# A change to a kernel

A Trainium2 kernel in raw Bass. Each change is traced through the code before it is run; then its result is given, and at the end why.

## The inputs

From the reference program:

~~~python
D_MODEL = 1024
BATCH = 1
SEQ = 256
DEPTH = 2
HEAD_DIM = 64
N_MIX_HEADS = 12
SWA_KV_HEADS = 3
SWA_WINDOW = 128
DIL_GROUPS = ((128, 1), (512, 4), (2048, 16))
DIL_HEADS = 4
MAX_DIL = 16
N_MEM = 256
MEM_HEADS = 4
BLOCK = 128
N_BUCKETS = 32
MAX_DISTANCE = 2048
D_FF = 3584
N_EXPERTS = 8
TOP_K = 2
EPS = 1e-5
NEG = -1e30
SWA_IN = N_MIX_HEADS * HEAD_DIM + 2 * SWA_KV_HEADS * HEAD_DIM + MEM_HEADS * HEAD_DIM
DIL_IN = len(DIL_GROUPS) * 3 * DIL_HEADS * HEAD_DIM + MEM_HEADS * HEAD_DIM
SWA_CAT = N_MIX_HEADS * HEAD_DIM + MEM_HEADS * HEAD_DIM
DIL_CAT = DIL_HEADS * HEAD_DIM + MEM_HEADS * HEAD_DIM
kernel_name = "hybrid_swa_sink_dilated_moe_trunk"
_drawn_inputs = setup_inputs
def setup_inputs(seed: int = 0) -> dict:
    key = jax.random.key(seed)
    ks = iter(jax.random.split(key, 32))
    f32 = jnp.float32
    n_even, n_odd = (DEPTH + 1) // 2, DEPTH // 2
    def nrm(shape, scale):
        return jax.random.normal(next(ks), shape, f32) * scale
    def gain(shape):
        return 1.0 + nrm(shape, 0.02)
    d = D_MODEL
    return {
        "x": nrm((BATCH, SEQ, d), 1.0),
        "mem": nrm((BATCH, N_MEM, d), 1.0),
        "rel_bias_table": nrm((N_BUCKETS, N_MIX_HEADS), 0.2),
        "mem_norm": gain((d,)),
        "norm_mix": gain((DEPTH, d)),
        "norm_ffn": gain((DEPTH, d)),
        "final_norm": gain((d,)),
        "swa_w_in": nrm((n_even, d, SWA_IN), d ** -0.5),
        "swa_sinks": nrm((n_even, N_MIX_HEADS), 0.5),
        "swa_w_mem_kv": nrm((n_even, d, 2 * MEM_HEADS * HEAD_DIM), d ** -0.5),
        "swa_w_out": nrm((n_even, SWA_CAT, d), SWA_CAT ** -0.5),
        "dil_w_in": nrm((n_odd, d, DIL_IN), d ** -0.5),
        "dil_w_mem_kv": nrm((n_odd, d, 2 * MEM_HEADS * HEAD_DIM), d ** -0.5),
        "dil_w_out": nrm((n_odd, DIL_CAT, d), DIL_CAT ** -0.5),
        "ffn_gate": nrm((n_even, d, D_FF), d ** -0.5),
        "ffn_up": nrm((n_even, d, D_FF), d ** -0.5),
        "ffn_down": nrm((n_even, D_FF, d), D_FF ** -0.5),
        "router": nrm((n_odd, d, N_EXPERTS), d ** -0.5),
        "moe_gate": nrm((n_odd, N_EXPERTS, d, D_FF), d ** -0.5),
        "moe_up": nrm((n_odd, N_EXPERTS, d, D_FF), d ** -0.5),
        "moe_down": nrm((n_odd, N_EXPERTS, D_FF, d), D_FF ** -0.5),
    }
def setup_inputs(seed=0):
    import zlib
    import numpy as np
    out = dict(_drawn_inputs(seed))
    spreads = {}
    factors = {'mem_norm': 6.672,
     'norm_mix': 5.164,
     'final_norm': 7.513,
     'swa_sinks': 6.37,
     'norm_ffn': 3.579}
    for name, (base, spread) in spreads.items():
        noise = np.random.default_rng([zlib.crc32(name.encode()), seed]).standard_normal(out[name].shape)
        drawn = base * np.exp(spread * noise) if base else spread * noise
        out[name] = __import__('jax').numpy.asarray(drawn.astype(out[name].dtype))
    for name, factor in factors.items():
        out[name] = (out[name] * factor).astype(out[name].dtype)
    return out
~~~

## The kernel

This version passes the check below. Parts that the changes do not touch are left out, as marked.

~~~python
from contextlib import ExitStack
import numpy as np
import concourse.bass as bass
from concourse import mybir
F32 = mybir.dt.float32
F32R = mybir.dt.float32r
I32 = mybir.dt.int32
ACT = mybir.ActivationFunctionType
ALU = mybir.AluOpType
AX = mybir.AxisListType
P = 128
D = 1024
# ... lines 13 to 16 left out
FCH = 512
STEPS = DFF // FCH
FT = FCH // P
# ... lines 20 to 33 left out
HALF = P // 2
# ... lines 35 to 44 left out
FFN_UNITS = STEPS * 6
PAIR_UNITS = 2 * FFN_UNITS
ROUNDS = PAIR_UNITS // RAW
def plan_units():
    first, n, ffn = [], 0, None
    for name, _, rows, _ in CHUNKS:
        if name == "di" and ffn is None:
            ffn, n = n, n + FFN_UNITS
        first.append(n)
        n += rows // 4
    return first, ffn, n
FIRST, FFN0, MOE0 = plan_units()
# ... lines 57 to 69 left out
def shape_constants():
# ... lines 71 to 84 left out
    c[:, 5 * P + 97:5 * P + 105] = [P, HALF] * PAIRS
# ... lines 86 to 109 left out
def wait(eng, sem, value):
    if not isinstance(value, int) or value > 0:
        eng.wait_ge(sem, value)
def free(ap, *dims):
    return bass.AP(ap.tensor, ap.offset, [list(ap.ap[0])] + [list(d) for d in dims])
def trunk(nc, x, mem, rel_bias_table, mem_norm, norm_mix, norm_ffn, final_norm, swa_w_in, swa_sinks,
# ... lines 116 to 127 left out
    with ctx:
        def sb(name, shape, dt=F32, scope=ctx):
            return scope.enter_context(nc.sbuf_tensor(name, shape, dt))
        def sem(name):
            return ctx.enter_context(nc.semaphore(name))
# ... lines 133 to 150 left out
        ident, anti, before, ones, iota1 = (mats[:, i * P:(i + 1) * P] for i in range(5))
# ... lines 152 to 163 left out
        with ExitStack() as glu:
            thi = sb("thi", [P, FT, SEQ], F32R, scope=glu)
            tlo = sb("tlo", [P, FT, SEQ], F32R, scope=glu)
# ... lines 167 to 174 left out
            small_h = sb("small_h", [P, 2, FT * HALF], scope=glu)
            put = sb("put", [P, 2, SEQ], F32R, scope=glu)
            gate = sb("gate", [P, 2], scope=glu)
            both_halves = sb("both_halves", [P, HALF], scope=glu)
# ... lines 179 to 191 left out
        ps = ctx.enter_context(nc.psum_tensor("ps", [P, 8, 512], F32))
        x_in, ident_in, const_in, out_done = sem("x_in"), sem("ident_in"), sem("const_in"), sem("out_done")
        first_in, first_hi, first_lo = sem("first_in"), sem("first_hi"), sem("first_lo")
        mem_in = [sem("mem_in0"), sem("mem_in1")]
        onehot_in, table_in, sink_in, rw_in = sem("onehot_in"), sem("table_in"), sem("sink_in"), sem("rw_in")
        gain_in, x_gain_in = [sem("gain_in0"), sem("gain_in1")], sem("x_gain_in")
        mem_gain_in, mem_gain_turned, mem_gain_ready = (
            sem("mem_gain_in"), sem("mem_gain_turned"), sem("mem_gain_ready"))
        eps_set, warm_set = sem("eps_set"), sem("warm_set")
        raw_full = [sem(f"raw_full{i}") for i in range(RAW)]
        hi_ready, lo_ready, units_done = sem("hi_ready"), sem("lo_ready"), sem("units_done")
        table_one, rows_mm, rows_sb, rows_out, bias_in = (
            sem("table_one"), sem("rows_mm"), sem("rows_sb"), sem("rows_out"), sem("bias_in"))
        sq_done, std_done, rstd_done, hn_done = sem("sq_done"), sem("std_done"), sem("rstd_done"), sem("hn_done")
        tr_done, xhi_ready, xlo_ready = sem("tr_done"), sem("xhi_ready"), sem("xlo_ready")
        chunk_done, ev_act, ev_dve, y0_done = sem("chunk_done"), sem("ev_act"), sem("ev_dve"), sem("y0_done")
        qkT_done, qk_ready, s_done, nmr_done, nm_ready = (
            sem("qkT_done"), sem("qk_ready"), sem("s_done"), sem("nmr_done"), sem("nm_ready"))
        p_ready, pT_done, pT_ready, o_done, o_out = (
            sem("p_ready"), sem("pT_done"), sem("pT_ready"), sem("o_done"), sem("o_out"))
        fexp_in, fexp_out, cat_done = sem("fexp_in"), sem("fexp_out"), sem("cat_done")
        dve_chain = sem("dve_chain")
        g_done, silu_ready, act_ready, t_done, thi_ready, tlo_ready = (
            sem("g_done"), sem("silu_ready"), sem("act_ready"), sem("t_done"), sem("thi_ready"), sem("tlo_ready"))
        zero_set, ffn_added = sem("zero_set"), sem("ffn_added")
        xtf_ready, logit_done, top_in, top_exp, rank_in, rank_done, comb_ready, table_ready = (
            sem("xtf_ready"), sem("logit_done"), sem("top_in"), sem("top_exp"), sem("rank_in"), sem("rank_done"),
            sem("comb_ready"), sem("table_ready"))
        nhi_ready, nlo_ready = sem("nhi_ready"), sem("nlo_ready")
        pick_ready, gx_done, put_done, gxhi, gxlo, put_now = (
            sem("pick_ready"), sem("gx_done"), sem("put_done"), sem("gxhi"), sem("gxlo"), sem("put_now"))
# ... lines 223 to 228 stand in the diff
        part_sq, part_ms = sem("part_sq"), sem("part_ms")
        block = ctx.enter_context(nc.Block())
        items = [[], []]
        for i in range(NH):
            items[0].append((i * HD, 768 + i // 4 * HD, 960 + i // 4 * HD))
            base = i // 4 * 768 + i % 4 * HD
            items[1].append((base, base + 256, base + 512))
        for m in range(MH):
            items[0].append((1152 + m * HD, m * HD, 256 + m * HD))
            items[1].append((2304 + m * HD, m * HD, 256 + m * HD))
# ... lines 239 to 242 left out
        B_UA, B_GA, B_UB, B_GB = 0, 2, 1, 3
# ... lines 244 to 257 left out
            return [(t * n + i, i) for i in range(n)]
        def part(x3, half, t):
            return x3[:, 4 * half:4 * half + 4, t * P:(t + 1) * P]
        def four(bank):
            return ps[:, bank, :].rearrange("p (k t) -> p k t", k=4)
        def turned(parity):
            half = slice(parity * P, (parity + 1) * P)
            return thi[:, :, half], tlo[:, :, half]
        def turned_last(t):
            tile = slice(t * P, (t + 1) * P)
# ... lines 268 to 275 stand in the diff
            return (act_h, silu)[part][:, 1, :].rearrange("p (k t) -> p k t", k=FT)
        def pair_unit(pair, i):
            return MOE0 + PAIR_UNITS * pair + i + 1
        def two(bank):
            return ps[:, bank, :].rearrange("p (k t) -> p k t", k=2)
        K2 = SWA_IN
        def keys_twice(t):
            dst = free(proj[:, t, K2:K2 + 1], (2 * HD, 3), (HD, 2), (1, HD))
            col = 768 - CHUNKS[C_SI + 1][3]
            return dst, free(ps[:, 4 + 2 * ((C_SI + 1) % 2) + t, col:col + 1], (HD, 3), (0, 2), (1, HD))
# ... lines 286 to 291 left out
        def _(sp):
# ... lines 293 to 333 left out
            def load_steps(pair, a, b):
# ... lines 335 to 342 left out
                load_two(MOE0 + PAIR_UNITS - 4, r, moe_out, a + 2 * STEPS - 2)
                load_two(MOE0 + PAIR_UNITS - 2, r, moe_out, b + 2 * STEPS - 2)
# ... lines 345 to 397 left out
        def _(act):
# ... lines 399 to 402 left out
            def cut(c, rounds):
                act.wait_ge(raw_full[c % RAW], 16 * uses(c, rounds))
                wait(act, units_done, c + RAW * rounds - HIS + 1)
                act.activation(whi[:, c % HIS, 0:span(c)], raw[:, c % RAW, 0:span(c)], ACT.Copy).then_inc(hi_ready, 1)
            def cut_upto(n):
                while nxt[0] < n:
                    cut(nxt[0], 0)
                    nxt[0] += 1
            def preload(func):
                column = 48 + preloads[0]
                preloads[0] += 1
                act.activation(stats[:, column:column + 1], ident[:, 0:1], func)
# ... lines 415 to 426 left out
            def xT_hi(op, t):
# ... lines 428 to 433 left out
                for b, half in token_banks(op, t):
                    act.wait_ge(tr_done, TR0[op] + b + 1)
                    act.activation(part(xhi, half, t), four(b), ACT.Copy).then_inc(xhi_ready, 1)
            def mem_hi(half):
                for t in range(TILES):
                    b = 2 * t + half
                    act.wait_ge(tr_done, TR0[T_MEM] + b + 1)
                    for j in range(4):
                        kt = 4 * half + j
                        last = act.activation(xhi[:, kt, t * P:(t + 1) * P], ps[:, b, j * P:(j + 1) * P], ACT.Copy,
                                              scale=mem_gain[:, kt:kt + 1])
                    last.then_inc(xhi_ready, 1)
            def chunk_out(c, dst):
# ... lines 447 to 450 left out
                if c == C_SI + 1:
                    act.activation(*keys_twice(0), ACT.Copy, scale=rstd[:, 2 * k:2 * k + 1])
                act.activation(dst, ps[:, chunk_bank(c, 0), 0:CHUNKS[c][1]], ACT.Copy, scale=rstd[:, 2 * k:2 * k + 1])\
                    .then_inc(ev_act, 1)
            def attention(layer):
                base = ITEMS * layer
                for n in range(ITEMS + 1):
                    if n < ITEMS and n % 2 == 0:
# ... lines 459 to 461 left out
                        act.activation(qk[:, pair % 2, :], ps[:, 0, :], ACT.Copy).then_inc(qk_ready, 1)
                    if n >= 1:
                        i = n - 1
                        bank = score_bank(i)
# ... lines 466 to 469 left out
                        for qb, (a, b) in enumerate([(0, w0), (w0, w0 + SEQ)]):
                            scores = probs[:, i % 3, a:b] if i < NH else ps[:, bank, a:b]
# ... lines 472 to 478 left out
            def glu_silu(t, ev, signal, value, scale=1.0):
                act.wait_ge(signal, value)
                act.activation(silu[:, t, :], ps[:, B_G[t], :], ACT.Silu, scale=scale).then_inc(silu_ready, 1)
            def glu_thi(t, ev, unit, dst):
                act.wait_ge(t_done, ev + 1)
                wait(act, units_done, unit)
                act.activation(dst, ps[:, B_G[t], :].rearrange("p (k t) -> p k t", k=FT), ACT.Copy)\
# ... lines 486 to 489 left out
            act.activation(mem_gain, ps[:, 4, 0:KT], ACT.Copy).then_inc(mem_gain_ready, 1)
            act.wait_ge(mem_gain_ready, 1)
            mem_hi(0)
            for j in range(4):
# ... lines 494 to 497 left out
                act.activation(whi[:, 0, j * 512:(j + 1) * 512], raw[:, 0, j * 512:(j + 1) * 512], ACT.Copy)\
# ... lines 499 to 514 left out
            for layer in range(2):
                act.wait_ge(rows_mm, layer + 1)
                act.activation(rows[:, layer, :], ps[0:NH, 4 + layer, 0:RLEN], ACT.Copy, scale=8.0).then_inc(rows_sb, 1)
# ... lines 518 to 535 left out
            preload(ACT.Silu)
            for i in range(4):
                cut(FFN0 + 2 + i, 0)
# ... lines 539 to 543 left out
            def dense_step(s, odd, last=False):
                for i in range(4):
                    cut(FFN0 + 6 * odd + i, s - odd)
                glu_silu(0, s * TILES, g_done, s + 1, rstd[:, 4:5])
                glu_silu(1, s * TILES + 1, units_done, s * 6 + FFN0 + 2, rstd[:, 5:6])
                for i in range(2):
                    cut(FFN0 + 6 * odd + 4 + i, s - odd)
# ... lines 551 to 580 left out
            def route_turned(t):
                for b, half in token_banks(T_ROUTE, t):
                    act.wait_ge(tr_done, TR0[T_ROUTE] + b + 1)
                    act.activation(part(xtf, half, t), four(b), ACT.Copy).then_inc(xtf_ready, 1)
            def n_hi(t):
                act.wait_ge(hn_done, normed(4, t))
                act.activation(nhi[:, t, :], hn[:, t, :], ACT.Copy).then_inc(nhi_ready, 1)
# ... lines 588 to 598 left out
            preload(ACT.Silu)
            def gather_hi(pair):
                for b in range(4):
                    act.wait_ge(gx_done, 4 * pair + b + 1)
                    act.activation(xhi[:, 2 * b:2 * b + 2, 0:P + HALF], two(B_X[b])[:, :, 0:P + HALF], ACT.Copy)\
                        .then_inc(gxhi, 1)
            def put_out(pair):
                act.wait_ge(put_done, pair + 1)
                act.activation(put[:, :, :].rearrange("p o t -> p (o t)"), ps[:, B_PUT, :], ACT.Copy).then_inc(put_now, 1)
                act.activation(gate[:, :], ps[:, B_GATE, 0:2], ACT.Copy).then_inc(put_now, 1)
            def y_hi(odd, b):
                dst = (yhi, yhi_b)[odd]
                act.activation(dst[:, b * 512:(b + 1) * 512], ps[:, B_Y[odd][b], :], ACT.Copy, scale=gate[:, odd:odd + 1])\
                    .then_inc(yhi_ready, 1)
            def large_silu(pair, s, unit):
                act.wait_ge(units_done, unit)
                act.activation(silu[:, 0, :], ps[:, B_GA, :], ACT.Silu).then_inc(silu_a, 1)
            def large_thi(pair, s):
                act.wait_ge(turned_a, STEPS * pair + s + 1)
                act.activation(thi[:, :, 0:P], ps[:, B_GA, :].rearrange("p (k t) -> p k t", k=FT), ACT.Copy)\
                    .then_inc(thi_a, 1)
# ... lines 620 to 628 stand in the diff
            def experts(pair, first=False, final=False):
                r = ROUNDS * pair
                if not first:
                    act.wait_ge(units_done, pair_unit(pair - 1, PAIR_UNITS - 3))
                    for b in range(2):
                        y_hi(0, b)
                    cut(MOE0 + 1, r)
                    cut(MOE0 + 2, r)
                    act.wait_ge(units_done, pair_unit(pair - 1, PAIR_UNITS - 1))
                    for b in range(2):
                        y_hi(1, b)
                for i in range(3, 7):
                    cut(MOE0 + i, r)
                large_silu(pair, 0, pair_unit(pair, 3))
                for i in range(7, 9):
                    cut(MOE0 + i, r)
                large_thi(pair, 0)
                sums_of(0, pair_unit(pair, 5))
                put_out(pair)
                cut(MOE0 + 9, r)
                sums_of(1, pair_unit(pair, 7))
# ... lines 650 to 655 stand in the diff
                        cut(c + i, rs)
                    small_thi(pair, s - 1)
                    for i in range(5, 7):
                        cut(c + i, rs)
                    sums_of(0, unit + 3)
                    for i in range(7, 9):
                        cut(c + i, rs)
                    large_silu(pair, s, unit + 5)
                    for i in range(9, 11):
                        cut(c + i, rs)
                    sums_of(1, unit + 7)
                    for i in range(11, 13):
# ... lines 668 to 673 stand in the diff
                small_thi(pair, STEPS - 1)
                if not final:
                    cut(MOE0 + PAIR_UNITS, r)
                    gather_hi(pair + 1)
            gather_hi(0)
            experts(0, first=True)
            act.wait_ge(pairs_ready, 1)
            middle = act.value_load(jobs_i[0:1, 0:1], min_val=PAIRS - 2, max_val=2 * PAIRS - 2)
            with act.Fori(0, middle) as k:
                experts(k + 1)
            experts(middle + 1, final=True)
            preload(ACT.Sqrt)
            act.wait_ge(units_done, pair_unit(middle + 1, PAIR_UNITS - 3))
# ... lines 687 to 690 left out
            act.wait_ge(units_done, pair_unit(middle + 1, PAIR_UNITS - 1))
# ... lines 692 to 704 left out
        def _(dve):
# ... lines 706 to 711 left out
            def cut(c, rounds):
                dve.wait_ge(hi_ready, c + RAW * rounds + 1)
                wait(dve, units_done, c + RAW * rounds - LOS + 1)
                n = span(c)
                dve.tensor_tensor(wlo[:, c % LOS, 0:n], raw[:, c % RAW, 0:n], whi[:, c % HIS, 0:n].bitcast(F32),
                                  ALU.subtract).then_inc(lo_ready, 1)
            def cut_upto(n):
                while nxt[0] < n:
                    cut(nxt[0], 0)
# ... lines 721 to 726 left out
            def gained(k, t, src, signal, value):
                dve.wait_ge(signal, value)
                wait_gain(k)
                dve.tensor_tensor(hn[:, t, :], src[:, t, :], gain[:, k % 2, :], ALU.mult).then_inc(hn_done, 1)
# ... lines 731 to 733 left out
            def norm(k, t, src):
# ... lines 735 to 737 left out
                dve.scalar_tensor_tensor(hn[:, t, :], src[:, t, :], rstd[:, 2 * k + t:2 * k + t + 1],
                                         gain[:, k % 2, :], ALU.mult, ALU.mult).then_inc(hn_done, 1)
            def xT_lo(op, t):
                for b, half in token_banks(op, t):
                    dve.wait_ge(xhi_ready, TR0[op] + b + 1)
                    dve.tensor_tensor(part(xlo, half, t), four(b), part(xhi, half, t).bitcast(F32), ALU.subtract)\
                        .then_inc(xlo_ready, 1)
            def mem_lo(half):
                dve.wait_ge(mem_gain_ready, 1)
                for t in range(TILES):
                    b = 2 * t + half
                    dve.wait_ge(xhi_ready, TILES * half + t + 1)
                    for j in range(4):
                        kt = 4 * half + j
                        cols = slice(t * P, (t + 1) * P)
                        last = dve.scalar_tensor_tensor(xlo[:, kt, cols], ps[:, b, j * P:(j + 1) * P],
                                                        mem_gain[:, kt:kt + 1], xhi[:, kt, cols].bitcast(F32),
                                                        ALU.mult, ALU.subtract)
                    last.then_inc(xlo_ready, 1)
            def chunk_out(c, dst):
# ... lines 758 to 762 left out
                if c == C_SI + 1:
                    dve.tensor_scalar(*keys_twice(1), own, None, ALU.mult)
                dve.tensor_scalar(dst, ps[:, chunk_bank(c, 1), 0:CHUNKS[c][1]], own, None, ALU.mult).then_inc(ev_dve, 1)
            def chunk_add(c, t):
# ... lines 767 to 771 left out
                dve.tensor_tensor(h[:, t, cols], h[:, t, cols], ps[:, chunk_bank(c, t), :], ALU.add)\
# ... lines 773 to 776 left out
            def attention(layer, factors, weights):
                base = ITEMS * layer
                for n in range(1, ITEMS + 3):
                    i = n - 1
                    if i < ITEMS:
                        dve.wait_ge(s_done, base + i + 1)
                        bank = score_bank(i)
# ... lines 784 to 788 left out
                        for qb, (a, b) in enumerate([(0, w0), (w0, w0 + SEQ)]):
                            most = sm[:, 16 * qb + i:16 * qb + i + 1]
                            if i < NH:
                                last = dve.tensor_tensor_reduce(probs[:, i % 3, a:b], ps[:, bank, a:b],
                                                                bias[:, i, SEQ - (b - a):SEQ], 1.0, LOWEST,
                                                                ALU.add, ALU.max, most)
                            else:
                                last = dve.tensor_reduce(most, ps[:, bank, a:b], AX.X, ALU.max)
                            last.then_inc(nmr_done, 1)
                        dve.wait_ge(nmr_done, 2 * (base + i + 1))
                        dve.tensor_scalar(free(sm[:, 32 + i:33 + i], (16, 2)), free(sm[:, i:i + 1], (16, 2)), -0.125,
                                          None, ALU.mult).then_inc(nm_ready, 1)
# ... lines 801 to 815 left out
            def memory_out(layer, t, dst):
                dve.wait_ge(o_done, 4 * (4 * layer + 4))
                dve.tensor_tensor(dst.rearrange("p (i d) -> p i d", i=MH),
                                  ps[:, 7, t * SEQ:(t + 1) * SEQ].rearrange("p (i d) -> p i d", i=MH),
                                  free(sm[:, 108 + 16 * t:109 + 16 * t], (1, MH), (0, HD)), ALU.mult)\
                    .then_inc(cat_done, 1)
            def factors0():
# ... lines 823 to 827 left out
                link(dve.tensor_scalar(sm[:, 256:268], sm[:, 496:508], -1.0, None, ALU.mult))
# ... lines 829 to 831 left out
            def weights0():
# ... lines 833 to 836 left out
                link(dve.tensor_tensor(tmp, f, den[:, :, 0:NH], ALU.mult))
                link(dve.tensor_tensor(tmp, tmp, es, ALU.add))
                link(dve.reciprocal(tmp, tmp))
                link(dve.tensor_tensor(wts[:, :, 0:NH], f, tmp, ALU.mult))
# ... lines 841 to 848 left out
            def weights1():
# ... lines 850 to 853 left out
                link(dve.tensor_tensor(sm[:, 200:224].rearrange("p (q i) -> p q i", q=2),
                                       sm[:, 128:152].rearrange("p (q i) -> p q i", q=2), den[:, :, 0:NH], ALU.mult))
                link(dve.tensor_tensor(tot, tmp[:, :, 0, :], tmp[:, :, 1, :], ALU.add))
                link(dve.tensor_tensor(tot, tot, tmp[:, :, 2, :], ALU.add))
                link(dve.reciprocal(tot, tot))
                for g in range(3):
                    last = dve.tensor_tensor(wts[:, :, 4 * g:4 * g + 4], f[:, :, g, :], tot, ALU.mult)
                link(last)
            def glu_scaled(t, ev):
                dve.wait_ge(silu_ready, ev + 1)
                dve.scalar_tensor_tensor(act_h[:, t, :], ps[:, B_U[t], :], rstd[:, 4 + t:5 + t], silu[:, t, :], ALU.mult,
                                         ALU.mult).then_inc(act_ready, 1)
            def glu_mul(t, ev):
                dve.wait_ge(silu_ready, ev + 1)
                dve.tensor_tensor(act_h[:, t, :], ps[:, B_U[t], :], silu[:, t, :], ALU.mult).then_inc(act_ready, 1)
            def glu_tlo(t, ev, both):
                hi, lo = both
                dve.wait_ge(thi_ready, ev + 1)
                dve.tensor_tensor(lo, ps[:, B_G[t], :].rearrange("p (k t) -> p k t", k=FT), hi.bitcast(F32),
# ... lines 873 to 903 left out
            for t in range(TILES):
                dve.tensor_tensor(hn[:, t, 0:NH * HD].rearrange("p (i d) -> p i d", i=NH), oraw[:, t, 0:NH, :],
                                  free(sm[:, 96 + 16 * t:97 + 16 * t], (1, NH), (0, HD)), ALU.mult)
# ... lines 907 to 923 left out
            for i in range(4):
                cut(FFN0 + 2 + i, 0)
# ... lines 926 to 930 left out
            def dense_step(s, odd, last=False):
                for i in range(4):
                    cut(FFN0 + 6 * odd + i, s - odd)
                for t in range(TILES):
                    glu_scaled(t, s * TILES + t)
                for i in range(2):
                    cut(FFN0 + 6 * odd + 4 + i, s - odd)
# ... lines 938 to 946 left out
            def ffn_add(t):
# ... lines 948 to 951 left out
                for b in range(2):
                    dve.tensor_tensor(h[:, t, b * 512:(b + 1) * 512], h[:, t, b * 512:(b + 1) * 512],
                                      ps[:, B_Y[t][b], :], ALU.add).then_inc(ffn_added, 1)
# ... lines 955 to 966 left out
            for t in range(TILES):
                link(dve.tensor_tensor(oraw[:, t, 0:NH, :], oraw[:, t, 0:NH, :],
                                       free(sm[:, 96 + 16 * t:97 + 16 * t], (1, NH), (0, HD)), ALU.mult))
                o = oraw[:, t, :, :].rearrange("p i d -> p (i d)")
                link(dve.tensor_tensor(hn[:, t, 0:256], o[:, 0:256], o[:, 256:512], ALU.add))
                dve.tensor_tensor(hn[:, t, 0:256], hn[:, t, 0:256], o[:, 512:NH * HD], ALU.add)
# ... lines 973 to 983 left out
            dve.tensor_tensor(both_halves[:, :], ident[:, 0:HALF], ident[:, HALF:P], ALU.add).then_inc(halves_set, 1)
# ... lines 985 to 1002 left out
            link(dve.tensor_tensor(eq.rearrange("p (t c) -> p t c", t=2), eq.rearrange("p (t c) -> p t c", t=2),
                                   free(tri[:, 0:1], (0, 2), (1, 64)), ALU.mult))
            link(dve.tensor_tensor(gt, gt, eq, ALU.add))
            dve.tensor_reduce(top, l3, AX.X, ALU.max)
            link(dve.tensor_reduce(rank, gt.rearrange("p (t f) -> p t f", f=NE), AX.X, ALU.add))
# ... lines 1008 to 1020 left out
            link(dve.scalar_tensor_tensor(rt[:, 368:384], ps[:, B_RANK, 0:16], 1.0, sel, ALU.add, ALU.mult))
            dve.wait_ge(rank_done, 2)
            dve.tensor_copy(counts, ps[:, B_RANK + 2, 0:NE])
            link(dve.tensor_tensor(ordered, ps[:, B_RANK + 2, 0:NE], tie_break, ALU.add))
            link(dve.tensor_tensor(less.rearrange("p (e f) -> p e f", f=NE), free(ordered[:, 0:1], (0, NE), (1, NE)),
                                   free(ordered[:, 0:1], (1, NE), (0, NE)), ALU.is_lt))
            link(dve.tensor_reduce(count_rank, less.rearrange("p (e f) -> p e f", f=NE), AX.X, ALU.add))
            link(dve.tensor_tensor(one3, free(count_rank[:, 0:1], (0, NE), (1, NE)),
                                   free(job_rank[:, 0:1], (1, NE), (0, NE)), ALU.is_equal))
            link(dve.tensor_tensor(place, twice, free(rt[:, 368:369], (NE, 2), (0, NE), (1, NE)), ALU.mult))
            link(dve.tensor_reduce(pos[:, :, 0:NE], place, AX.X, ALU.add))
            def make_pick(t, col):
                dve.tensor_scalar(pick[:, t, 0, :], iota1, pos[:, t, col(0)], None, ALU.is_equal).then_inc(pick_ready, 1)
                dve.tensor_scalar(pick[:, t, 1, :].rearrange("p (r s) -> p r s", r=2), free(iota1[:, 0:1], (0, 2), (1, HALF)),
# ... lines 1035 to 1037 left out
            def expert_numbers():
                link(dve.tensor_tensor(number, one3, free(expert_no[:, 0:1], (0, NE), (1, NE)), ALU.mult))
                link(dve.tensor_reduce(rt[:, 528:536], number, AX.X, ALU.add))
                dve.tensor_copy(jobs_i[0:1, 2:2 + NE], rt[0:1, 528:536])
                dve.tensor_copy(jobs_i[0:1, 2 + NE:2 + 2 * NE], rt[0:1, 528:536]).then_inc(table_ready, 1)
            def combine_gates():
                dve.wait_ge(top_exp, 1)
                link(dve.tensor_tensor(ex, ex, sel.rearrange("p (t e) -> p t e", t=2), ALU.mult))
                link(dve.tensor_reduce(tot, ex, AX.X, ALU.add))
                link(dve.reciprocal(tot, tot))
                link(dve.tensor_tensor(all_gates.rearrange("p (t e) -> p t e", t=2), ex, free(tot, (1, 2), (0, NE)), ALU.mult))
                link(dve.tensor_tensor(gates, twice, free(all_gates[:, 0:1], (NE, 2), (0, NE), (1, NE)), ALU.mult))
                link(dve.tensor_reduce(comb[:, :, 0:NE], gates, AX.X, ALU.add))
                dve.tensor_copy(comb[:, :, NE:COLS], comb[:, :, 0:NE]).then_inc(comb_ready, 1)
            def rest_of_jobs():
                load_of_job, over, last_over = rt[:, 536:544], rt[:, 544:552], rt[:, 552:560]
                dve.tensor_tensor(pos[:, :, NE:COLS], pos[:, :, 0:NE], free(room[:, 0:1], (0, 2), (1, NE)), ALU.subtract)
                link(dve.tensor_tensor(load_of, one3, free(counts[:, 0:1], (0, NE), (1, NE)), ALU.mult))
                link(dve.tensor_reduce(load_of_job, load_of, AX.X, ALU.add))
                link(dve.tensor_tensor(over, load_of_job, room, ALU.is_gt))
                link(dve.tensor_tensor(last_over, over, pair_no, ALU.mult))
                link(dve.tensor_reduce(rt[:, 560:561], last_over, AX.X, ALU.max))
                dve.tensor_scalar(rt[:, 561:562], rt[:, 560:561], PAIRS - 2.0, None, ALU.add)
                link(dve.tensor_scalar(rt[:, 562:563], rt[:, 560:561], float(PAIRS), None, ALU.add))
# ... lines 1062 to 1066 left out
            def gather_lo(pair):
                for b in range(4):
                    dve.wait_ge(gxhi, 4 * pair + b + 1)
                    k = slice(2 * b, 2 * b + 2)
                    dve.tensor_tensor(xlo[:, k, 0:P], two(B_X[b])[:, :, 0:P], xhi[:, k, 0:P].bitcast(F32), ALU.subtract)
                    dve.tensor_tensor(xhi[:, k, P + HALF:2 * P], two(B_X[b])[:, :, P + HALF:2 * P],
                                      xhi[:, k, P:P + HALF].bitcast(F32), ALU.subtract).then_inc(gxlo, 1)
            def y_lo(pair, odd):
                hi, lo = ((yhi, ylo), (yhi_b, ylo_b))[odd]
                for b in range(2):
                    dve.wait_ge(yhi_ready, 4 * pair + 2 * odd + 1 + b)
                    dve.scalar_tensor_tensor(lo[:, b * 512:(b + 1) * 512], ps[:, B_Y[odd][b], :], gate[:, odd:odd + 1],
                                             hi[:, b * 512:(b + 1) * 512].bitcast(F32), ALU.mult, ALU.subtract)\
                        .then_inc(ylo_ready, 1)
            def add_scattered(pair):
                for n in range(4):
                    dve.wait_ge(sc_done, 4 * pair + 1 + n)
                    t, b = n // 2, n % 2
                    dve.tensor_tensor(h[:, t, b * 512:(b + 1) * 512], h[:, t, b * 512:(b + 1) * 512],
                                      ps[:, B_SC[n], :], ALU.add).then_inc(h_added, 1)
            def large_mul(pair, s):
                dve.wait_ge(silu_a, STEPS * pair + s + 1)
                dve.tensor_tensor(act_h[:, 0, :], ps[:, B_UA, :], silu[:, 0, :], ALU.mult).then_inc(act_a, 1)
            def large_tlo(pair, s):
# ... lines 1091 to 1099 stand in the diff
                dve.tensor_tensor(small_t(1), small_act(), small_t(0).bitcast(F32), ALU.subtract).then_inc(tlo_b, 1)
            def experts(pair, first=False, final=False):
                r = ROUNDS * pair
                if not first:
                    y_lo(pair - 1, 0)
                    cut(MOE0 + 1, r)
                    cut(MOE0 + 2, r)
                    y_lo(pair - 1, 1)
                for i in range(3, 6):
                    cut(MOE0 + i, r)
                large_mul(pair, 0)
                if not first:
                    add_scattered(pair - 1)
                for i in range(6, 8):
                    cut(MOE0 + i, r)
                if first:
                    rest_of_jobs()
                with dve.Fori(1, STEPS) as s:
# ... lines 1118 to 1125 stand in the diff
                    small_tlo(pair, s - 1)
                    for i in range(5, 9):
                        cut(c + i, rs)
                    large_mul(pair, s)
                    for i in range(9, 12):
                        cut(c + i, rs)
                if not final:
# ... lines 1133 to 1140 stand in the diff
                if not final:
                    cut(MOE0 + PAIR_UNITS, r)
                    gather_lo(pair + 1)
            expert_numbers()
            cut_upto(MOE0 + 2)
            gather_lo(0)
            cut_upto(MOE0 + 3)
            combine_gates()
            experts(0, first=True)
            dve.wait_ge(pairs_ready, 1)
# ... lines 1151 to 1156 left out
            def add_half(b, t):
                cols = slice(b * 512, (b + 1) * 512)
                dve.wait_ge(sc_done, 4 * middle + 4 + 2 * b + t + 1)
                dve.tensor_tensor(h[:, t, cols], h[:, t, cols], ps[:, B_SC_LAST[2 * t + b], :], ALU.add).then_inc(h_added, 1)
# ... lines 1161 to 1163 left out
            for t in range(TILES):
                dve.wait_ge(part_sq, t + 1)
                dve.tensor_scalar(part_mean[:, t:t + 1], part_sum[:, t:t + 1], 1.0 / D, EPS, ALU.mult, ALU.add)\
# ... lines 1167 to 1170 left out
        def _(pe):
# ... lines 1172 to 1175 left out
            def keep_warm(bank, n):
                for _ in range(n):
                    pe.matmul(ps[:, bank, 0:SEQ], ident, mats[:, 0:SEQ], start=True, stop=True)
            def transpose_x(op, t):
                turned = op in (T_CAT0, T_CAT1)
                for b, half in token_banks(op, t):
                    for j in range(4):
                        kt = 4 * half + j
                        rows_ = memx if op == T_MEM else hn
                        dst, src = ps[:, b, j * P:(j + 1) * P], rows_[:, t, kt * P:(kt + 1) * P]
                        if turned:
                            last = pe.matmul(dst, src, anti, start=True, stop=True)
                        else:
                            last = pe.transpose(dst, src, ident)
# ... lines 1190 to 1193 left out
            def chunk(c, op=None, between=None, by_tile=False, at=0, by_unit=False):
# ... lines 1195 to 1203 left out
                for step, (i, t) in enumerate(order):
# ... lines 1205 to 1212 left out
                    for j in range(4):
                        kt = 4 * i + j
# ... lines 1215 to 1219 left out
                        last = three(dst, xhi[:, kt, t * P:(t + 1) * P], xlo[:, kt, t * P:(t + 1) * P],
                                     whi[:, u % HIS, cols], wlo[:, u % LOS, cols], kt == 0, kt == 4 * n_units - 1)
# ... lines 1222 to 1227 left out
            def attention(layer):
                base = ITEMS * layer
                for n in range(ITEMS + 4):
                    if n < ITEMS and n % 2 == 0:
# ... lines 1232 to 1236 left out
                        for t in range(TILES):
# ... lines 1238 to 1241 left out
                            last = pe.transpose(ps[:, 0, SEQ + t * P:SEQ + (t + 1) * P], keys, ident)
# ... lines 1243 to 1266 left out
                    if 0 <= i < ITEMS:
                        pe.wait_ge(p_ready, 2 * (base + i + 1))
                        wait(pe, pT_ready, base + i - 1)
                        for j in range(3 if i < NH else 4):
                            last = pe.transpose(ps[:, 1 + (base + i) % 2, j * P:(j + 1) * P],
                                                probs[:, i % 3, j * P:(j + 1) * P], ident)
# ... lines 1273 to 1288 left out
            def in_tile(c, rounds, t, bank, half):
                for j in range(4):
                    kt = 4 * half + j
                    cols = slice(j * FCH, (j + 1) * FCH)
                    rows_ = slice(t * P, (t + 1) * P)
                    last = three(ps[:, bank[t], :], xhi[:, kt, rows_], xlo[:, kt, rows_],
                                 whi[:, c % HIS, cols], wlo[:, c % LOS, cols], kt == 0, kt == KT - 1)
                return last
            def unit_in(c, rounds, tiles, bank, half, first_tile_done=None):
                pe.wait_ge(lo_ready, c + RAW * rounds + 1)
                for t in range(tiles):
                    last = in_tile(c, rounds, t, bank, half)
# ... lines 1301 to 1317 left out
            def hidden_t(t, ev):
                pe.wait_ge(act_ready, ev + 1)
                for j in range(FT):
                    last = pe.transpose(ps[:, B_G[t], j * P:(j + 1) * P], act_h[:, t, j * P:(j + 1) * P], ident)
# ... lines 1322 to 1337 left out
            pe.transpose(ps[:, 4, 0:KT], gain_rows[:, :], ident[0:KT, 0:KT]).then_inc(mem_gain_turned, 1)
# ... lines 1339 to 1420 left out
            for t in range(TILES):
                for c in (C_DO, C_DO + 1):
# ... lines 1423 to 1425 left out
                    for kt in range(4):
                        cols = slice(kt * 512, (kt + 1) * 512)
                        last = three(ps[:, chunk_bank(c, t), :], xhi[:, kt, t * P:(t + 1) * P],
                                     xlo[:, kt, t * P:(t + 1) * P], whi[:, u % HIS, cols], wlo[:, u % LOS, cols],
                                     kt == 0, kt == 3)
# ... lines 1431 to 1434 left out
            for t in range(TILES):
# ... lines 1436 to 1439 left out
                for kt in range(KT):
                    if kt % 4 == 0:
                        pe.wait_ge(xtf_ready, 2 * t + kt // 4 + 1)
                    last = pe.matmul(ps[:, B_LG[t], 0:NE], xtf[:, kt, t * P:(t + 1) * P], rw[:, kt, :],
                                     start=kt == 0, stop=kt == KT - 1)
# ... lines 1445 to 1448 left out
            pe.matmul(ps[:, B_RANK, 0:NE], before, sel[0], start=True, stop=True)
            pe.matmul(ps[:, B_RANK, NE:2 * NE], ones, sel[0], start=True, stop=False)
            pe.matmul(ps[:, B_RANK, NE:2 * NE], before, sel[1], start=False, stop=True).then_inc(rank_done, 1)
            pe.matmul(ps[:, B_RANK + 2, 0:NE], ones, sel[0], start=True, stop=False)
            pe.matmul(ps[:, B_RANK + 2, 0:NE], ones, sel[1], start=False, stop=True).then_inc(rank_done, 1)
            def gather(pair, first=False):
                pe.wait_ge(pick_ready, 4 * pair + 4)
                for kt in range(KT):
                    dst = ps[:, B_X[kt // 2], kt % 2 * SEQ:(kt % 2 + 1) * SEQ]
                    for n, (t, part) in enumerate([(t, part) for t in range(TILES) for part in (nhi, nlo)]):
# ... lines 1459 to 1464 stand in the diff
                for odd in range(2):
                    for t in range(TILES):
                        pe.transpose(ps[:, B_PUT, odd * SEQ + t * P:odd * SEQ + (t + 1) * P],
                                     pick[:, t, odd, :].bitcast(F32), ident)
                pe.wait_ge(comb_ready, 1)
                for odd in range(2):
                    for t in range(TILES):
                        last = pe.matmul(ps[:, B_GATE, odd:odd + 1], pick[:, t, odd, :].bitcast(F32),
                                         comb[:, t, bass.ds(2 * pair + odd, 1)], start=t == 0, stop=t == 1)
                last.then_inc(put_done, 1)
            def place(odd, lo, b, bank, start, stop):
                src = ((yhi, ylo), (yhi_b, ylo_b))[odd][lo]
                for t in range(TILES):
                    last = pe.matmul(ps[:, bank[2 * t + b], :], put[:, odd, t * P:(t + 1) * P],
# ... lines 1479 to 1502 left out
            def small_in(c, rounds, bank, half):
                pe.wait_ge(lo_ready, c + RAW * rounds + 1)
                for j in range(4):
                    kt = 4 * half + j
                    cols = slice(j * FCH, (j + 1) * FCH)
                    both, own = xhi[:, kt, P:2 * P], xhi[:, kt, P:P + HALF]
                    hi, lo = whi[:, c % HIS, cols], wlo[:, c % LOS, cols]
                    if kt < KT - 1:
                        pe.matmul(ps[:, bank, :], both, hi, start=kt == 0, stop=False)
                        last = pe.matmul(ps[0:HALF, bank, :], own, lo, start=False, stop=False)
                    else:
                        pe.matmul(ps[0:HALF, bank, :], own, lo, start=False, stop=False)
                        last = pe.matmul(ps[:, bank, :], both, hi, start=False, stop=True)
                last.then_inc(units_done, 1)
            def small_products(c, half, j, b, stop):
                ft = 2 * half + j
                cols = slice(j * D + b * 512, j * D + b * 512 + 512)
                pe.matmul(ps[0:HALF, B_Y[1][b], :], thi[:, ft, P:P + HALF], wlo[:, c % LOS, cols], start=False, stop=False)
# ... lines 1521 to 1525 left out
                        last = small_products(c, half, j, b, final and half == 1 and j == 1)
                last.then_inc(units_done, 1)
            def small_out_by_halves(c, rounds):
                for b in range(2):
                    for i in range(2):
                        pe.wait_ge(lo_ready, c + i + RAW * rounds + 1)
                        for j in range(2):
                            last = small_products(c + i, i, j, b, i == 1 and j == 1)
                        if b == 1:
                            last.then_inc(units_done, 1)
# ... lines 1536 to 1546 stand in the diff
                for j in range(FT):
                    last = pe.transpose(ps[:, B_GA, j * P:(j + 1) * P], act_h[:, 0, j * P:(j + 1) * P], ident)
                last.then_inc(turned_a, 1)
            def large_out(c, rounds, half, final=False):
                unit_out(c, rounds, [(thi[:, :, 0:P], tlo[:, :, 0:P])], half, final)
            def experts(pair, first=False, final=False):
                r = ROUNDS * pair
                for i in range(2):
                    pe.wait_ge(gxlo, 4 * pair + 2 * i + 2)
                    unit_in(MOE0 + i, r, 1, (B_UA,), i)
                for i in range(2):
                    unit_in(MOE0 + 2 + i, r, 1, (B_GA,), i)
                if not first:
                    scatter(pair - 1)
                for i in range(2):
                    small_in(MOE0 + 4 + i, r, B_UB, i)
                large_t(pair, 0)
                if not first:
                    pe.wait_ge(h_added, 4 * pair)
                put_turned(pair)
                for i in range(2):
                    small_in(MOE0 + 6 + i, r, B_GB, i)
                pe.wait_ge(put_now, 2 * pair + 2)
                clear_y(TILES)
                fold(pair, 0)
                with pe.Fori(1, STEPS) as s:
# ... lines 1573 to 1578 stand in the diff
                    for i in range(2):
                        unit_in(c + 4 + i, rs, 1, (B_GA,), i)
                    pe.wait_ge(act_b, STEPS * pair + s)
                    for i in range(2):
                        small_in(c + 6 + i, rs, B_GB, i)
                    for i in range(2):
                        large_out(c + 8 + i, rs, i)
                    large_t(pair, s)
                    pe.wait_ge(tlo_b, STEPS * pair + s)
                    for i in range(2):
                        small_out(c + 10 + i, rs, i)
                    fold(pair, s)
                pe.wait_ge(tlo_a, STEPS * pair + STEPS)
                for i in range(2):
                    large_out(MOE0 + PAIR_UNITS - 4 + i, r, i, True)
# ... lines 1594 to 1596 left out
                if final:
                    small_out_by_halves(MOE0 + PAIR_UNITS - 2, r)
                else:
                    for i in range(2):
                        small_out(MOE0 + PAIR_UNITS - 2 + i, r, i, True)
# ... lines 1602 to 1605 left out
            gather(0, first=True)
            keep_warm(6, 1)
            experts(0, first=True)
# ... lines 1609 to 1635 left out
~~~

## The check

Each version is built for the chip and then run in the instruction-level simulator with its race detector on. The run must end, and the outputs must be finite and agree with the reference within bounds. A version can fail by a data race, a semaphore race, a deadlock, NaN or inf, wrong values, a read of memory that it has not written, or a refusal by the build. The simulator fills memory that was never written with NaN and refuses most reads of bytes that still belong to an earlier tile.

## Change 1, to the kernel above

~~~diff
--- before.py
+++ after.py
@@ -223,6 +223,8 @@
         silu_a, act_a, turned_a, thi_a, tlo_a = (
             sem("silu_a"), sem("act_a"), sem("turned_a"), sem("thi_a"), sem("tlo_a"))
         halves_set, sums_out, folded = sem("halves_set"), sem("sums_out"), sem("folded")
+        up_turned, up_added, gate_added = sem("up_turned"), sem("up_added"), sem("gate_added")
+        up_copied, gate_copied = sem("up_copied"), sem("gate_copied")
         silu_b, act_b, thi_b, tlo_b = sem("silu_b"), sem("act_b"), sem("thi_b"), sem("tlo_b")
         pairs_ready, y_half = sem("pairs_ready"), sem("y_half")
         yhi_ready, ylo_ready, sc_done, h_added = sem("yhi_ready"), sem("ylo_ready"), sem("sc_done"), sem("h_added")
@@ -268,8 +270,10 @@
             return tuple(a[:, :].rearrange("p (k t) -> p k t", k=FT)[:, :, tile] for a in (yhi, ylo))
         def small_t(part):
             return thi[:, :, P + HALF * part:P + HALF * (part + 1)]
-        def small_folded(part):
-            return ps[:, B_GB, (1 - part) * FT * HALF:(2 - part) * FT * HALF]
+        def turned_half(bank, half):
+            return ps[:, bank, :].rearrange("p (k t) -> p k t", k=FT)[:, :, half * HALF:(half + 1) * HALF]
+        def turned_both(bank):
+            return ps[:, bank, :].rearrange("p (k two t) -> p k t two", k=FT, two=2)
         def small_act():
             return small_h[:, 1, :].rearrange("p (k t) -> p k t", k=FT)
         def small_sums(part):
@@ -620,9 +624,15 @@
             def sums_of(part, unit):
                 act.wait_ge(units_done, unit)
                 act.activation(small_sums(part), four((B_UB, B_GB)[part]), ACT.Copy).then_inc(sums_out, 1)
+            def second_halves(pair, s):
+                act.wait_ge(folded, STEPS * pair + s + 1)
+                act.activation(small_h[:, 0, :].rearrange("p (k t) -> p k t", k=FT), turned_half(B_GB, 1), ACT.Copy)\
+                    .then_inc(gate_copied, 1)
+                act.wait_ge(up_turned, STEPS * pair + s + 1)
+                act.activation(small_act(), turned_half(B_UB, 1), ACT.Copy).then_inc(up_copied, 1)
             def small_silu(pair, s):
-                act.wait_ge(folded, STEPS * pair + s + 1)
-                act.activation(small_h[:, 0, :], small_folded(1), ACT.Silu).then_inc(silu_b, 1)
+                act.wait_ge(gate_added, STEPS * pair + s + 1)
+                act.activation(small_h[:, 0, :], small_h[:, 0, :], ACT.Silu).then_inc(silu_b, 1)
             def small_thi(pair, s):
                 act.wait_ge(act_b, STEPS * pair + s + 1)
                 act.activation(small_t(0), small_act(), ACT.Copy).then_inc(thi_b, 1)
@@ -650,6 +660,7 @@
                 with act.Fori(1, STEPS) as s:
                     c, rs = MOE0 - 4, r + 2 * s
                     unit = pair_unit(pair, 12 * s - 4)
+                    second_halves(pair, s - 1)
                     cut(c + 2, rs)
                     small_silu(pair, s - 1)
                     for i in range(3, 5):
@@ -668,6 +679,7 @@
                         cut(c + i, rs)
                     large_thi(pair, s)
                     cut(c + 13, rs)
+                second_halves(pair, STEPS - 1)
                 cut(MOE0 + PAIR_UNITS - 2, r)
                 small_silu(pair, STEPS - 1)
                 cut(MOE0 + PAIR_UNITS - 1, r)
@@ -1091,9 +1103,17 @@
                 dve.wait_ge(thi_a, STEPS * pair + s + 1)
                 dve.tensor_tensor(tlo[:, :, 0:P], ps[:, B_GA, :].rearrange("p (k t) -> p k t", k=FT),
                                   thi[:, :, 0:P].bitcast(F32), ALU.subtract).then_inc(tlo_a, 1)
+            def small_up(pair, s):
+                dve.wait_ge(up_copied, STEPS * pair + s + 1)
+                dve.tensor_tensor(small_act(), turned_half(B_UB, 0), small_act(), ALU.add).then_inc(up_added, 1)
+            def small_gate(pair, s):
+                dve.wait_ge(gate_copied, STEPS * pair + s + 1)
+                dve.tensor_tensor(small_h[:, 0, :].rearrange("p (k t) -> p k t", k=FT), turned_half(B_GB, 0),
+                                  small_h[:, 0, :].rearrange("p (k t) -> p k t", k=FT), ALU.add).then_inc(gate_added, 1)
             def small_mul(pair, s):
                 dve.wait_ge(silu_b, STEPS * pair + s + 1)
-                dve.tensor_tensor(small_h[:, 1, :], small_folded(0), small_h[:, 0, :], ALU.mult)\
+                dve.wait_ge(up_added, STEPS * pair + s + 1)
+                dve.tensor_tensor(small_h[:, 1, :], small_h[:, 1, :], small_h[:, 0, :], ALU.mult)\
                     .then_inc(act_b, 1)
             def small_tlo(pair, s):
                 dve.wait_ge(thi_b, STEPS * pair + s + 1)
@@ -1118,8 +1138,10 @@
                     c, rs = MOE0 - 4, r + 2 * s
                     cut(c, rs)
                     large_tlo(pair, s - 1)
-                    for i in range(1, 3):
-                        cut(c + i, rs)
+                    cut(c + 1, rs)
+                    small_gate(pair, s - 1)
+                    small_up(pair, s - 1)
+                    cut(c + 2, rs)
                     small_mul(pair, s - 1)
                     for i in range(3, 5):
                         cut(c + i, rs)
@@ -1133,8 +1155,10 @@
                     build_pick(pair + 1)
                 cut(MOE0 + PAIR_UNITS - 4, r)
                 large_tlo(pair, STEPS - 1)
-                for i in range(1, 3):
-                    cut(MOE0 + PAIR_UNITS - 4 + i, r)
+                cut(MOE0 + PAIR_UNITS - 3, r)
+                small_gate(pair, STEPS - 1)
+                small_up(pair, STEPS - 1)
+                cut(MOE0 + PAIR_UNITS - 2, r)
                 small_mul(pair, STEPS - 1)
                 cut(MOE0 + PAIR_UNITS - 1, r)
                 small_tlo(pair, STEPS - 1)
@@ -1459,6 +1483,8 @@
                         last = pe.matmul(dst, part[:, t, kt * P:(kt + 1) * P], pick[:, t, :, :], start=n == 0, stop=n == 3)
                     if kt % 2 == 1:
                         last.then_inc(gx_done, 1)
+                    if kt == 1 and not first:
+                        pe.wait_ge(up_added, STEPS * pair)
                     if kt == KT - 3 and not first:
                         pe.wait_ge(act_b, STEPS * pair)
             def put_turned(pair):
@@ -1536,11 +1562,13 @@
                     if b == 0:
                         last.then_inc(y_half, 1)
             def fold(pair, s):
+                pe.wait_ge(sums_out, 2 * (STEPS * pair + s) + 1)
+                for j in range(FT):
+                    last = pe.transpose(ps[:, B_UB, j * P:(j + 1) * P], small_sums(0)[:, j, :], ident)
+                last.then_inc(up_turned, 1)
                 pe.wait_ge(sums_out, 2 * (STEPS * pair + s) + 2)
-                for part in range(2):
-                    for j in range(FT):
-                        last = pe.matmul(small_folded(part)[:, j * HALF:(j + 1) * HALF], small_sums(part)[:, j, :],
-                                         both_halves[:, :], start=True, stop=True)
+                for j in range(FT):
+                    last = pe.transpose(ps[:, B_GB, j * P:(j + 1) * P], small_sums(1)[:, j, :], ident)
                 last.then_inc(folded, 1)
             def large_t(pair, s):
                 pe.wait_ge(act_a, STEPS * pair + s + 1)
@@ -1573,6 +1601,7 @@
                     c, rs = MOE0 - 4, r + 2 * s
                     for i in range(2):
                         unit_in(c + i, rs, 1, (B_UA,), i)
+                    pe.wait_ge(up_added, STEPS * pair + s)
                     for i in range(2):
                         small_in(c + 2 + i, rs, B_UB, i)
                     pe.wait_ge(tlo_a, STEPS * pair + s)
~~~

### Trace

1. The hunks in order.
 - Five semaphores are added: up_turned, up_added, gate_added, up_copied and gate_copied.
 - `small_folded` is replaced by `turned_half` (64 columns of each 128-column group of a bank) and `turned_both`.
 - ACT gains `second_halves`, which copies half 1 of B_GB and B_UB to small_h. `small_silu` now works in place on small_h[:, 0].
 - ACT calls `second_halves` at the top of the Fori and once after it.
 - DVE gains `small_up` and `small_gate`. `small_mul` now reads only SBUF.
 - Both are called between cut(c + 1) and cut(c + 2), and in the tail.
 - PE `gather` waits on up_added after kt == 1.
 - `fold` becomes four transposes into B_UB and four into B_GB.
 - PE waits on up_added before the B_UB `small_in`.

2. Do the values remain the same sum? `small_in` uses `both` = xhi[:, kt, P:2P], so rows 0..63 hold hi tokens and rows 64..127 hold the lo part times hi weights. The `own`×lo product lands in rows 0..63. The result for a token is row t plus row 64+t. A transpose of `small_sums(part)[:, j, :]` [128,128] gives [128 columns, 128 rows] at j*P. `turned_half(bank, 0)` is tokens 0..63 and half 1 is the residual rows. Their sum is what `both_halves` produced. Part 0 goes to B_UB (up) and part 1 to B_GB (gate), matching `four((B_UB, B_GB)[part])`. Silu is applied after the add. The values agree.

3. Shapes and legality. `turned_half` is [128,4,64]. small_h is [P,2,256], and its views with k=4 are [128,4,64]. Each DVE add takes one PSUM input, which the Trainium skill's PSUM page allows (at most one), and writes fp32 SBUF. All operands start at partition 0, so no quadrant mismatch arises in `small_mul` with its two SBUF inputs. The transposes use ident with act_h and silu slices; act_h is already transposed so in `large_t`. The silu buffer's declaration is left out, but the old fold matmul paired it with the F32 both_halves. `turned_both` is never called.

4. Unit numbering. DFF is 3584, so STEPS=7 and PAIR_UNITS=84. Twelve units and two rounds per trip give RAW=6. Trip s=1 has c+12 = MOE0+8: units 8,9 UA, 10,11 UB, 12,13 GA, 14,15 GB, 16,17 large_out, 18,19 small_out. Trip 6 ends at 79, and the tail has 80..83.

5. Can fold overwrite B_UB while ACT still reads it? `pe.wait_ge(sums_out, 2 * (STEPS * pair + s) + 1)`: for pair 0, s 0 this is 1, met by `sums_of(0, ...)`. ACT issues the two sums alternately and completes in order, so value 2n+1 can only mean part 0 of step n. Then 2n+2 covers B_GB. While PE writes bank 1, ACT may read bank 3, a different bank. No collision.

6. Who reads the turned banks, and when are they reused? For s=0: folded=1 → ACT copies B_GB half 1 → gate_copied=1 → DVE adds B_GB half 0. ACT meanwhile waits up_turned 1 and copies B_UB half 1, so the two engines sit on banks 1 and 3. DVE `small_up` waits up_copied=1 before touching bank 1. ACT and DVE never share a bank.
 PE at s=1 waits up_added ≥ 1 before writing B_UB, after both of its readers. At the middle trip s=4 the wait is 4, given by `small_up(pair, 3)`; at s=6 it is 6. B_GB is guarded by act_b ≥ s; `small_mul` waits silu_b, which followed gate_added, which followed gate_copied. Both readers are behind it.

7. The pair boundary. `gather(pair)` waits up_added ≥ 7*pair before kt=2, i.e. before B_X[1], and act_b before kt=6, i.e. before B_X[3]. The definition of B_X is left out; the waits match an order with B_UB at index 1 or later and B_GB last. The next `small_in` into B_UB comes after gather and after gxlo, so it needs no wait of its own. The B_PUT and B_GATE numbers are unseen too. PE writes B_GB before waiting on put_now and clears the Y banks after it, which fits banks outside 1 and 3.

8. small_h slot 0. ACT's gate copy overwrites what `small_mul` of the previous step read. ACT already passed `act.wait_ge(act_b, ...)` in `small_thi` of that step. DVE then adds in place after gate_copied, ACT runs silu after gate_added, and DVE multiplies after silu_b. Every handover has a wait.

9. small_h slot 1 is the suspicious one: formerly only DVE wrote it. ACT's `up_copied` copy could overwrite values that `small_tlo` of the previous step still reads. ACT waits on thi_b nowhere and on tlo_b nowhere. However, it waits folded for step s, and PE reaches fold(s) only after `pe.wait_ge(tlo_b, STEPS * pair + s)`, which is small_tlo(s-1). Trip 1: fold(1) gives folded=2 after tlo_b ≥ 1. At step 0 of the next pair, DVE's small_tlo(6) precedes `gather_lo(pair + 1)`, and PE waits gxlo 4*pair+4 before any of that pair's folding. ACT's own `small_thi` read precedes in queue order and its consumer chain (thi_b → tlo_b) proves it complete. The slot is safe.

10. DVE read after write. The skill says a same-engine read needs a semaphore. `small_mul` reads slot 1 written by `small_up`, and `dve.wait_ge(up_added, STEPS * pair + s + 1)` is present. Its slot 0 goes through silu_b.

11. The sums buffers. act_h[:, 1] is rewritten by sums_of(0) at the next step; ACT has by then passed folded in second_halves, and folded sits on the last of all eight transposes. silu[:, 1] likewise.

12. Deadlock? ACT now waits folded before cut(c + 2). Does fold(s-1) need unit c+2? Its last preceding unit is c-1, and ACT has already cut through c+1 (`cut(c + 13, rs)` of the prior trip, or cut(MOE0 + 9) before the loop). DVE has cut through c-1. So folded arrives. DVE then does cut(c), large_tlo, cut(c+1), and small_gate waits only on ACT's first copy. cut(c+1) asks for units_done c+2-LOS; LOS is left out, but that cut's position ahead of the small work is unchanged. ACT cut(c+2), then gate_added is met by DVE without needing c+2. PE runs c and c+1 on DVE cuts issued before small_gate, then waits up_added, which DVE gives before cut(c+2). No cycle.

13. The tail. ACT second_halves(6) waits folded 7*pair+7, given at trip 6. DVE does cut 80, large_tlo, cut 81, small_gate(6), small_up(6), cut 82, small_mul. PE needs 80 and 81 for large_out, which precede the new waits. gather's up_added wait is weaker than its existing act_b wait, since small_mul follows small_up. In the final pair, any hi/lo split of y by ACT follows small_thi(6), hence act_b, so late reuse of banks 1 and 3 through those values is ordered too.

14. Pair 0, s=0: nothing is read before being written; small_h slots are filled by ACT before DVE reads. Rows 64..127 of the sums are written by the `both` matmuls. Roughly a hundred semaphores are in use, under the 256 on the core, of which some are reserved.

15. Weighing. No open fault was found. The riskiest new access is ACT's write of small_h[:, 1] against DVE's small_tlo of the previous step, closed by PE's tlo_b wait ahead of fold together with `act.wait_ge(folded, ...)`. What remains is the unseen order of B_X. The forecast is that the check is passed.

Verdict before the run: it passes the check (chance of passing: 88 in 100).

### Result

The version passed the check. It also gave the right result on a Trainium2 chip.

## Why change 1 passed

A near version failed with a data race:

~~~text
PsumBankConflict: PSUM bank conflict (core 0): PE WRITE(ps) and the earlier Activation READ(ps) both use PSUM bank 1, partitions 0-31, and nothing orders them: the earlier instruction is Activation instruction #409 and engine PE is only synchronized with Activation instructions through #407.
Prior Instruction I-1411 : ACT Activation wait:S[up_turned]>=7 out=[dt.float32@small_h_set+256:[[512, 128], [1, 256]]] in=[dt.float32@ps_set+576:[[4096, 128], [128, 4], [1, 64]], 0, 1, 0] func=ActivationFunctionType.Copy  update:S[up_copied]++1
[cut]
~~~

From that version to this one:

~~~diff
--- before.py
+++ after.py
@@ -1484,4 +1484,6 @@
                     if kt % 2 == 1:
                         last.then_inc(gx_done, 1)
+                    if kt == 1 and not first:
+                        pe.wait_ge(up_added, STEPS * pair)
                     if kt == KT - 3 and not first:
                         pe.wait_ge(act_b, STEPS * pair)
~~~

The change gives bank 1 two late readers. `fold` now transposes the up sums into `B_UB`; ACT copies one half in `second_halves` and DVE adds the other in `small_up`. In the loop, `pe.wait_ge(up_added, STEPS * pair + s)` guards the next write, but step 6 is followed by the next pair's `gather`. There the added `pe.wait_ge(up_added, STEPS * pair)` after `kt == 1` keeps the order: for pair 1 it asks for 7, which `small_up(0, 6)` gives after `up_copied` 7.

The near version lacks only that wait. Its message names the ACT copy waiting `up_turned` >= 7, reading `ps+576` (512 + 64, so bank 1, half 1), and a PE write to bank 1. The PE instruction is not named; likely it is `gather(1)` at `kt` 2 or 3 into `B_X[1]`. The `act_b` wait stands after `kt` 5, too late for that bank. Before the change, `small_folded` used `B_GB` alone, and the only ACT read of `B_UB` there, `sums_of(0, ...)`, was covered by `fold`'s `sums_out` wait.

The deciding rule is in the message and the Trainium skill's PSUM page: two engines' accesses to one bank and quadrant must be ordered, whatever the columns. A chip run of the near version: not run.

The trace in hindsight. The forecast was right. Step 7 decided it: it placed the `up_added` wait "before kt=2, i.e. before B_X[1]", at 7*pair. Step 6 closed the same bank inside the loop. Step 15 ranked the `small_h[:, 1]` handover as riskiest and left the order of `B_X` as the remaining doubt; the message puts the exposed access in bank 1, which fits step 7's reading, and the pass settles that doubt for the simulator. Step 7 rested on the left-out values of `B_X`, `B_PUT` and `B_GATE`, step 12 on the left-out `LOS`, and step 3 on the unseen declaration of `silu`; the pass shows none of them caused a fault here.

To carry over. When a change gives a PSUM bank new readers on other engines, find every next writer of that bank, including the one after the last loop trip in another phase, and check that a wait covering those readers stands before its first write to that bank.
